# A change to a kernel

A Trainium2 kernel in raw Bass. Each change is traced through the code before it is run; then its result is given, and at the end why.

## The inputs

From the reference program:

~~~python
D_MODEL = 2048
BATCH = 1
SEQ = 256
DEPTH = 1
CHUNK = 64
Q_BLOCK = 128
N_MIXERS = 3
RMS_EPS = 1e-6
SB_HEADS = 16
SB_HEAD_DIM = D_MODEL // SB_HEADS
HG_HEADS = 16
HG_KEY_DIM = D_MODEL // HG_HEADS
HG_VAL_DIM = D_MODEL // HG_HEADS
HG_WIDTH = HG_HEADS * HG_KEY_DIM
MLA_HEADS = 16
MLA_NOPE = 128
MLA_ROPE = 64
MLA_V = 128
MLA_Q_RANK = 768
MLA_KV_RANK = 512
ROPE_THETA = 10000.0
D_FF = 4 * D_MODEL
MIX_WIDTH = D_MODEL
POOL_WIDTH = MIX_WIDTH // 2
POOL_WINDOWS = (2, 4, 8, 16)
POOL_GROUPS = len(POOL_WINDOWS)
POOL_GROUP_DIM = POOL_WIDTH // POOL_GROUPS
NSA_HEADS = 16
NSA_HEAD_DIM = (MIX_WIDTH - POOL_WIDTH) // NSA_HEADS
NSA_KV_GROUPS = 4
NSA_Q_PER_KV = NSA_HEADS // NSA_KV_GROUPS
KV_WIDTH = NSA_KV_GROUPS * NSA_HEAD_DIM
N_BRANCH = 3
CMP_BLOCK = 32
CMP_STRIDE = 16
CMP_HIDDEN = 256
SEL_BLOCK = 64
N_SEL = 8
WINDOW = 512
FORCE_SCORE = 1e4
IN_SPLITS = (POOL_WIDTH, NSA_HEADS * NSA_HEAD_DIM) + (KV_WIDTH,) * 6 + (NSA_HEADS * N_BRANCH,)
REL_BUCKETS = 32
def setup_inputs(seed=0):
    out = dict(first_inputs(seed))
    for name, value in second_inputs(seed + 1).items():
        if name != "x":
            out[name + "_2"] = value
    return out
def setup_inputs(seed=0):
    import zlib
    import numpy as np
    out = dict(_drawn_inputs(seed))
    spreads = {}
    factors = {'mix_norm_w_2': 2.977,
     'q_norm_w_2': 8.0,
     'k_norm_w_2': 8.0,
     'cmp_k_pos_2': 5.661,
     'cmp_k_b1_2': 35.467,
     'cmp_v_b1_2': 64.0,
     'pool_scale_2': 8.637,
     'ffn_norm_w_2': 16.879,
     'ple_norm_w_2': 64.0,
     'rel_bias_2': 2.975,
     'cmp_v_pos_2': 8.0}
    for name, (base, spread) in spreads.items():
        noise = np.random.default_rng([zlib.crc32(name.encode()), seed]).standard_normal(out[name].shape)
        drawn = base * np.exp(spread * noise) if base else spread * noise
        out[name] = __import__('jax').numpy.asarray(drawn.astype(out[name].dtype))
    for name, factor in factors.items():
        out[name] = (out[name] * factor).astype(out[name].dtype)
    return out
~~~

## The kernel

This version passes the check below. Parts that the changes do not touch are left out, as marked.

~~~python
from contextlib import ExitStack
import numpy as np
import concourse.bass as bass
from concourse import mybir
P = 128
F32 = mybir.dt.float32
U32 = mybir.dt.uint32
ALU = mybir.AluOpType
ACT = mybir.ActivationFunctionType
AX_X = mybir.AxisListType.X
S = 256
D = 2048
# ... lines 13 to 22 left out
G, R, DK = 4, 4, 64
CMP_L, CMP_S, CMP_H = 32, 16, 256
NCMP = S // CMP_S - CMP_L // CMP_S + 1
# ... lines 26 to 36 left out
def sums_of(jobs):
    return sum(2 if j in WIDE else 1 for j in jobs)
# ... lines 39 to 52 left out
X = {}
_n = 0
for _name, _count in _uses:
    X[_name] = _n
    _n += _count
def landed(j, q, d=0):
    return 16 * (j + 1 + (j >= J_CMP)) + 16 * d
def used(j, d=0):
    return 4 + 8 * (j + 1) + 8 * d
def win_width(n):
    return WIN_REST if WIN_BLOCKS[n] == 7 else 512
def pool_use(g):
    return X["pool"] + g - 1 if g else X["pool0"]
# ... lines 66 to 76 stand in the diff
    tri = (k >= q).astype(np.float32)
    ones = np.ones((P, P), np.float32)
    flip = (k + q == P - 1).astype(np.float32)
    strict = np.where(k < q, 0.0, NEG).astype(np.float32)
    neg = np.concatenate([strict, np.zeros((P, P), np.float32), strict], axis=1)
    iota = np.broadcast_to(np.arange(TOPK, dtype=np.float32), (P, TOPK))
    cst = np.concatenate([ident, tri, ones, flip, neg, iota], axis=1)
    band = np.zeros((S, 4, S), np.float32)
    for g, w in enumerate((2, 4, 8, 16)):
        for t in range(S):
            lo = max(t + 1 - w, 0)
            band[lo:t + 1, g, t] = np.float32(1.0) / np.float32(t + 1 - lo)
            band[t, g, t] -= 1.0
# ... lines 90 to 102 left out
def build(nc, a, out, line_dram):
    with ExitStack() as ctx:
        def sem(name):
            return ctx.enter_context(nc.semaphore(name))
# ... lines 107 to 124 left out
        big, big_at = place("big", 16384)
# ... lines 126 to 144 left out
        qnw = place("qnw", DK)[0]
        knw = place("knw", DK)[0]
# ... lines 147 to 150 left out
        nrm = place("nrm", 3 * 64)[0]
# ... lines 152 to 176 left out
        H_ = (v3(hTh, 0, 32, S), v3(hTl, 0, 32, S))
        qT, kT, V = v3(big, 0, 4, S), v3(big, 1024, 4, S), v3(big, 2048, MT, 512)
        tri_r, ones_r = sums_r[:, 0:P], sums_r[:, P:2 * P]
        sph, spl = v3(sps, 0, 4, TRI_W), v3(sps, 4 * TRI_W, 4, TRI_W)
        sphf = v3(sps[:, :].bitcast(F32), 0, 4, TRI_W)
        zm, ee, sp, at = (v3(big, 3072 + n * 1536, 4, TRI_W) for n in range(4))
        O_ = (v3(hTl, 1024, KC, S), v3(tmp_r, 0, KC, S))
        hTlf = hTl[:, :].bitcast(F32)
        U = v3(big, 0, MT, POOL_W)
        qn = big[:, 2048:4096].rearrange("p (m j r l d) -> p m j r l d", m=MT, j=2, r=R, l=2)
        qn3 = v3(big, 2048, MT * 16, DK)
        qTa = v3(big, 4096, 8, S)
        kvc = v3(big, 6144, MT, 1024)
# ... lines 190 to 196 stand in the diff
        Vcm = v3(big, 3584, G, DK)
        kcB = v3(big, 3840, 2, 2 * CPAD)
        kc2 = v3(big, 3968, 2, DK)
        flat = [tmp[:, v * 1024:(v + 1) * 1024].rearrange("p (l g c) -> p l g c", l=16, g=G) for v in range(2)]
        hid_rows = gbc[:, 1536:1792]
        mixT = v3(gbc, 0, 8, S)
        csc = big[:, 0:512].rearrange("p (l q r j c) -> p l q r j c", l=2, q=MT, r=R, j=2)
        csc3 = v3(big, 0, 32, CPAD)
        cex3 = v3(big, 512, 32, CPAD)
        Pc = big[:, 1024:2048].rearrange("p (q r g c) -> p q r g c", q=MT, r=R, g=G)
        Pc3 = v3(big, 1024, 8, P)
        sA = [v3(tmp, n * 512, 2, S) for n in range(4)]
        pA = [v3(tmp, 2048 + n * 512, 4, P) for n in range(2)] + [v3(big, 2048 + n * 512, 4, P) for n in range(2)]
        ob = v3(big, 0, MT, POOL_W)
        ot = v3(big, 3072, 8, DK)
# ... lines 212 to 234 left out
        bs = nrm[:, 0:12]
# ... lines 236 to 266 left out
        aux_evac = [sem(f"aux_evac{b}") for b in range(4)]
# ... lines 268 to 292 left out
        dve_link = sem("dve_link")
# ... lines 294 to 311 left out
        lg_done = sem("lg_done")
        s_ready = sem("s_ready")
        e_ready = sem("e_ready")
# ... lines 315 to 318 left out
        pv_done = sem("pv_done")
        o_added = sem("o_added")
# ... lines 321 to 350 left out
        def wait_aux_free(pe, k, more=0):
            if k >= 4:
                pe.wait_ge(aux_evac[k % 4], k // 4 + more)
        def wait_aux_evac(eng, k, more=0):
            eng.wait_ge(aux_evac[k % 4], k // 4 + 1 + more)
        def wait_acc_evac(eng, n, more=0):
            eng.wait_ge(acc_evac[n % 2], 2 * (n // 2) + 4 + more)
        block = ctx.enter_context(nc.Block())
        @block.sync
        def _(sp):
# ... lines 361 to 364 left out
            def job(j, w, n0, k0=0, width=512, d=0):
                rows = w.rearrange("(c p) n -> p c n", p=P)
                for q in range(4):
                    unit(j, q, v3(raw, q * 2048, 4, 512)[:, :, 0:width],
                         rows[:, k0 + 4 * q:k0 + 4 * q + 4, bass.ds(n0, width)], d=d)
            def wide_load(j, w, n0):
                rows = w.rearrange("(c p) n -> p c n", p=P)
                for q in range(4):
                    unit(j, q, v3(raw, q * 2048, 8, 256),
                         rows[:, 8 * (q % 2):8 * (q % 2) + 8, bass.ds(n0 + q // 2 * 256, 256)])
            rows = a["sb_w_qkv"].rearrange("(c p) n -> p c n", p=P)
            for n in range(NT):
                cols = slice(n * 512, n * 512 + 512)
                sp.dma_start(xr[:, :, cols], a["x"].rearrange("(m p) d -> p m d", p=P)[:, :, cols]).then_inc(x_landed[n], 16)
                unit(J_QKV, n, v3(raw, n * 2048, 4, 512), rows[:, 4 * n:4 * n + 4, 0:512])
# ... lines 380 to 391 left out
            for n in range(8):
                job(J_WIN + n, a["w_in"], WIN_BLOCKS[n] * 512, width=win_width(n))
                if n == 0:
                    for v, name in enumerate(("cmp_k_w2", "cmp_v_w2")):
                        sp.dma_start(v3(cst, P + v * P, 2, DK), a[name].rearrange("(h p) d -> p h d", p=P)
# ... lines 397 to 411 left out
            for q in range(4):
                rows = a[("cmp_k_w1", "cmp_v_w1")[q % 2]].rearrange("(l d) n -> d l n", d=DK)
                for half in range(2):
                    l0 = 16 * half + 8 * (q // 2)
                    unit(J_CMP, q, v3(raw, q * 2048, 8, CMP_H)[half * DK:(half + 1) * DK], rows[:, l0:l0 + 8, :], half == 0)
# ... lines 417 to 419 left out
            rows = a["w_out"].rearrange("(c p) n -> p c n", p=P)
            for t in range(4):
                for q in range(4):
                    n, k0 = 2 * (t % 2) + q // 2, 8 * (t // 2) + 4 * (q % 2)
                    unit(J_WOUT + t, q, v3(raw, q * 2048, 4, 512), rows[:, k0:k0 + 4, n * 512:n * 512 + 512])
# ... lines 425 to 434 left out
            rows = a["ple_w_gate"].rearrange("(c p) n -> p c n", p=P)
            for b in range(EG):
                sp.wait_ge(u_landed[GROUPS - 1][b], 16 * MT * per)
            for q in range(4):
                if q % 2 == 0:
                    sp.wait_ge(v_done[q // 2], MT * per * EG + EG)
                unit(J_GATE, q, v3(raw, q * 2048, 4, 512), rows[:, 4 * q:4 * q + 4, 0:512])
            for n in range(1, 4):
                job(J_GATE + n, a["ple_w_gate"], n * 512)
            for n in range(NT):
                for m in range(MT):
                    parts = 2 if n == NT - 1 and m == MT - 1 else 1
                    for h in range(parts):
                        cols = slice(n * 512 + h * 256, n * 512 + h * 256 + 512 // parts)
# ... lines 449 to 451 left out
        @block.scalar
        def _(act):
            links = [0]
            def link(ins):
                links[0] += 1
                ins.then_inc(act_link, 1)
                act.wait_ge(act_link, links[0])
# ... lines 459 to 466 left out
            for v, name in enumerate(("cmp_k", "cmp_v")):
                act.dma_start(tmp[88 + 2 * v:90 + 2 * v, 0:P], a[name + "_b1"].rearrange("(h p) -> h p", p=P)
                              ).then_inc(gain_landed, 16)
                for half in range(2):
                    act.dma_start(tmp[92 + 16 * v:108 + 16 * v, half * DK:(half + 1) * DK],
                                  a[name + "_pos"][16 * half:16 * half + 16, :]).then_inc(gain_landed, 16)
            act.dma_start(cst[:, P:], a["cst"][:, P:]).then_inc(cst_landed, 16)
            def squares(src, cols, sums, junk):
                for m in range(MT):
                    nc.scalar.activation(junk[m], src[:, m, cols], ACT.Square, accum_out=sums(m)).then_inc(sq_done, 1)
            def tile_squares(n, dst, junk=None):
                cols = slice(n * 512, n * 512 + 512)
# ... lines 479 to 516 left out
            act.dma_start(qnw[:, :], a["q_norm_w"].rearrange("(o d) -> o d", o=1).broadcast_to((P, DK))
                          ).then_inc(small_landed, 16)
            act.dma_start(knw[:, :], a["k_norm_w"].rearrange("(o d) -> o d", o=1).broadcast_to((P, DK))
# ... lines 520 to 596 left out
            def take_queries(u0):
                for u in range(u0, u0 + 2):
                    k = X["qt"] + u
                    act.wait_ge(aux_done, k + 1)
                    nc.scalar.copy(qTa[:, 2 * u:2 * u + 2, :], aux(k)[:, :].rearrange("p (c s) -> p c s", c=2)
                                   ).then_inc(aux_evac[k % 4], 1)
            def head_roots(n, at_, heads):
                act.wait_ge(head_ms, n + 1)
                nc.scalar.activation(nrm[:, at_ + 64:at_ + 64 + heads], nrm[:, at_:at_ + heads], ACT.Sqrt
                                     ).then_inc(head_rt, 1)
            for n in range(8):
# ... lines 608 to 617 left out
                if n < 7:
                    for hq in range(4):
                        conv(J_WIN + n + 1, hq, width=win_width(n + 1))
                        if n == 6 and hq == 0:
# ... lines 622 to 627 left out
                            opened.then_inc(aux_evac[k % 4], 1)
# ... lines 629 to 637 left out
                else:
                    for m in range(MT):
                        if blk < 2:
                            scaled_copy(U[:, m, blk * 512:blk * 512 + 512], ps[m][:, :], m).then_inc(acc_evac[n % 2], 1)
                        elif blk < 4:
                            for l in range(2):
                                q_raw = scaled_copy(qn[:, m, blk - 2, :, l, :], ps[m][:, l * 256:l * 256 + 256].rearrange(
                                    "p (r d) -> p r d", r=R), m)
# ... lines 646 to 654 left out
            nc.scalar.activation(nrm[:, 188:189], cst[:, 0:1], ACT.Gelu)
            act.wait_ge(pads_ready, 2)
            for h in range(2):
                k = X["hidt"] + h
                act.wait_ge(aux_done, k + 1)
                for v in range(2):
                    g1 = nc.scalar.activation(hc[:, v, h, :].rearrange("p (g c) -> p g c", g=G)[:, :, 0:CPAD],
                                              aux(k)[:, v * DK:(v + 1) * DK].rearrange("p (g c) -> p g c", g=G), ACT.Gelu,
                                              bias=b1c[:, 2 * v + h:2 * v + h + 1])
                g1.then_inc(aux_evac[k % 4], 1)
# ... lines 665 to 667 left out
                act.wait_ge(aux_done, k + 1)
                for c in range(2 * g, 2 * g + 2):
                    nc.scalar.activation(Ah_v[:, c, :], aux(k)[:, (c % 2) * S:(c % 2 + 1) * S], ACT.Copy,
                                         scale=psc[:, c:c + 1]).then_inc(a_hi, 1)
            pool_hi(0)
            act.wait_ge(cmp_shift, 1)
            nc.scalar.activation(cex3, cex3, ACT.Exp).then_inc(cmp_exp, 1)
            pool_hi(1)
            pool_hi(2)
            pool_hi(3)
            def wout_conv(w):
                conv(J_WOUT + w // 8, w % 8)
            def exps(u):
# ... lines 681 to 687 stand in the diff
                                         accum_out=nrm[:, sums:sums + 1]).then_inc(e_ready, 1)
            def take_turned(u):
                n = 2 * (att_unit(u)[1] + 1)
                act.wait_ge(turned, turn_use(u) + 1)
                if u >= 4:
                    act.wait_ge(pv_done, u - 3)
                nc.scalar.copy(pA[u % 4][:, 0:n, :], banks[4 + turn_use(u) % 2][:, 0:n * P].rearrange(
                    "p (n s) -> p n s", n=n)).then_inc(p_ready, 1)
            def out_hi(g):
                act.wait_ge(turned, out_turn_use(g) + 1)
                nc.scalar.copy(Ah_v[:, 8 + 2 * g:10 + 2 * g, :], banks[4 + out_turn_use(g) % 2][:, :].rearrange(
                    "p (c s) -> p c s", c=2)).then_inc(a_hi, 2)
            for w in range(4):
                wout_conv(w)
            act.wait_ge(co_done, 2)
            for n in range(2):
                nc.scalar.copy(ob[:, 0, n * 512:n * 512 + 512], banks[n][:, :]).then_inc(co_taken[0], 1)
            for s in range(40):
                if s < 32:
# ... lines 707 to 714 stand in the diff
            act.dma_start(gbc[:, :], a["ffn_norm_w"].rearrange("(o d) -> o d", o=1).broadcast_to((P, D))
                          ).then_inc(gbc_landed, 16)
            for n in range(NT):
                for w in range(20 + 4 * n, 24 + 4 * n):
                    if w < 32:
                        wout_conv(w)
                    else:
                        conv(J_WQ, w - 32)
                    if w in (25, 29):
                        take_tile("norm3", 3, n - 1)
                wait_acc_evac(act, A_WOUT + 8 + n)
                tile_squares(n, ss)
            def best_weights(block):
                act.wait_ge(best_shift, block + 1)
                m, h0, nh = blocks[block]
# ... lines 730 to 735 left out
            def take_scores(j, homes):
                for m in range(MT):
                    k = X["psc"] + 2 * j + m
                    act.wait_ge(aux_done, k + 1)
                    nc.scalar.copy(homes[m], aux(k)[:, :].rearrange("p (h k) -> p h k", h=4)).then_inc(aux_evac[k % 4], 1)
# ... lines 741 to 812 left out
            for n in range(NT):
# ... lines 814 to 823 left out
                for m in range(MT):
# ... lines 825 to 828 left out
                    if n == NT - 1 and m == MT - 1:
                        for h in range(2):
                            cols = slice(h * 256, h * 256 + 256)
# ... lines 832 to 836 left out
        @block.vector
        def _(dve):
            links = [0]
            def link(ins):
                links[0] += 1
                ins.then_inc(dve_link, 1)
                dve.wait_ge(dve_link, links[0])
            V_ = nc.vector
            def rms(n, squares):
# ... lines 846 to 849 left out
                link(V_.reciprocal(rstd[:, :], rt[:, :]))
# ... lines 851 to 863 left out
            def take_tile(name, gain, h0, n):
                for c in range(4 * n, 4 * n + 4):
# ... lines 866 to 871 left out
                    if c % 2:
                        lo.then_inc(aux_evac[k % 4], 1)
# ... lines 874 to 886 left out
            def add_tile(end, a_index, n):
                dve.wait_ge(parts_used, end)
                cols = slice(n * 512, n * 512 + 512)
# ... lines 890 to 892 left out
            def add_scaled_tile(end, a_index, n, scale):
                dve.wait_ge(parts_used, end)
                cols = slice(n * 512, n * 512 + 512)
# ... lines 896 to 898 left out
            def add_to_scaled_tile(end, a_index, n, scale):
                dve.wait_ge(parts_used, end)
                cols = slice(n * 512, n * 512 + 512)
# ... lines 902 to 908 left out
            V_.tensor_copy(gT[:, 0:16], aux(X["gain"])[:, 0:16]).then_inc(aux_evac[X["gain"] % 4], 1)
# ... lines 910 to 929 left out
            def log_weights(g):
                for h in range(4):
                    k = X["sb"] + 12 * g + 4 + h
                    dve.wait_ge(aux_done, k + 1)
                    V_.tensor_tensor(at[:, h, :], zm[:, h, :], aux(k)[:, 0:TRI_W], ALU.subtract
                                     ).then_inc(aux_evac[k % 4], 1)
            def take_outputs(g):
                for h in range(4):
                    k = X["sb"] + 12 * g + 8 + h
                    dve.wait_ge(o_hi, 4 * g + h + 1)
                    at_ = slice((4 * g + h) * S, (4 * g + h + 1) * S)
                    hi = slice(1024 + (4 * g + h) * S, 1024 + (4 * g + h + 1) * S)
                    V_.tensor_tensor(tmp_r[:, at_], aux(k)[:, 0:S], hTlf[:, hi], ALU.subtract).then_inc(aux_evac[k % 4], 1)
            def masked_logits(g):
                for h in range(4):
                    k = X["sb"] + 12 * g + h
                    dve.wait_ge(aux_done, k + 1)
                    V_.tensor_tensor(zm[:, h, :], aux(k)[:, 0:TRI_W], neg, ALU.add).then_inc(aux_evac[k % 4], 1)
            for g in range(SB_GROUPS):
# ... lines 949 to 951 left out
                rows = rbc[:, :].unsqueeze(1).broadcast_to((P, 2, S))
                def take_q(part):
                    add_halves(jq, part, big[:, 512 * part:512 * part + 512])
                    wait_acc_evac(dve, A_JOB[jq] + part)
                    V_.scalar_tensor_tensor(qT[:, 2 * part:2 * part + 2, :], qT[:, 2 * part:2 * part + 2, :], SB_SCALE, rows,
                                            ALU.mult, ALU.mult).then_inc(q_scaled, 1)
                def take_k(part):
                    add_halves(jq + 1, part, big[:, 1024 + 512 * part:1536 + 512 * part])
                    wait_acc_evac(dve, A_JOB[jq + 1] + part)
                    V_.tensor_tensor(kT[:, 2 * part:2 * part + 2, :], kT[:, 2 * part:2 * part + 2, :], rows, ALU.mult
# ... lines 962 to 970 left out
                else:
# ... lines 972 to 977 left out
                    for b in range(2):
                        V_.scalar_tensor_tensor(qT[:, 2 * b:2 * b + 2, :], banks[2 * (qa % 2) + b][:, :].rearrange(
                            "p (h s) -> p h s", h=2), SB_SCALE, rows, ALU.mult, ALU.mult).then_inc(acc_evac[qa % 2], 1)
# ... lines 981 to 1005 left out
            for half, (j1, j2, a1, a2) in enumerate(((J_W1, J_W2, A_W1, A_W2), (J_W1B, J_W2B, A_W1B, A_W2B))):
                for n in range(8):
# ... lines 1008 to 1018 left out
                    if half + n == 0:
# ... lines 1020 to 1022 left out
                        link(V_.reciprocal(rsq1[:, :], rsq1[:, :]))
                    dve.wait_ge(h_hi, 8 * half + n + 1)
                    cols = slice(n * 1024, n * 1024 + 1024)
                    V_.tensor_tensor(hTl[:, cols], h, hThf[:, cols], ALU.subtract).then_inc(h_ready, 1)
                for n in range(NT):
# ... lines 1028 to 1033 left out
                    if half:
# ... lines 1035 to 1037 left out
                        cols = slice(n * 512, n * 512 + 512)
                        for m in range(MT):
                            V_.tensor_tensor(xr[:, m, cols], xr[:, m, cols], gbc[:, cols], ALU.mult).then_inc(x2_ready, 1)
            def final_and_mix_norms():
# ... lines 1042 to 1045 left out
                link(V_.reciprocal(rfin[:, :], rt[:, :]))
# ... lines 1047 to 1052 left out
                link(V_.reciprocal(rmix[:, :], rt[:, :]))
# ... lines 1054 to 1056 left out
            def head_means(heads, at_, sq):
                link(V_.tensor_reduce(nrm[:, at_:at_ + heads], sq, AX_X, ALU.add))
                V_.tensor_scalar(nrm[:, at_:at_ + heads], nrm[:, at_:at_ + heads], 1.0 / DK, EPS, ALU.mult, ALU.add
                                 ).then_inc(head_ms, 1)
            def head_scale(t3, heads, at_, n):
                dve.wait_ge(head_rt, n + 1)
                link(V_.reciprocal(nrm[:, at_ + 128:at_ + 128 + heads], nrm[:, at_ + 64:at_ + 64 + heads]))
                r = nrm[:, at_ + 128:at_ + 128 + heads].unsqueeze(2)
                link(V_.tensor_tensor(t3, t3, r.broadcast_to((P, heads, DK)), ALU.mult))
            def flat_rows(v, pair):
                k = X["ct"] + 2 * v + pair
                dve.wait_ge(aux_done, k + 1)
                for half in range(2):
                    rows = slice(half * DK, (half + 1) * DK)
                    both = aux(k)[rows, :].rearrange("p (g s) -> p g s", g=2)[:, :, 16 * half:16 * half + 16 * NCMP]
                    for c in range(2):
                        last = V_.tensor_tensor(flat[v][rows, :, 2 * pair + c, 0:NCMP].rearrange("p l c -> p c l"),
                                                both[:, c, :].rearrange("p (c l) -> p c l", l=16),
                                                posT[v][rows, :].unsqueeze(1).broadcast_to((DK, NCMP, 16)), ALU.add)
                last.then_inc(aux_evac[k % 4], 1)
            qsq, ksq = v3(big, 0, 32, DK), v3(big, 0, 16, DK)
            for n in range(8):
                for hq in range(4, 8):
# ... lines 1080 to 1085 left out
                        head_squares(qn3, qsq)
                    if n == 2 and hq == 6:
                        head_means(32, 0, qsq)
                    if n == 3 and hq == 7:
                        for u in range(4):
                            flat_rows(u // 2, u % 2)
                    if n == 6 and hq == 4:
                        wait_acc_evac(dve, A_WIN + 3)
                        wait_acc_evac(dve, A_WIN + 4)
                        head_squares(kn3, ksq)
                    if n == 6 and hq == 5:
                        head_means(16, 32, ksq)
                    if n == 6 and hq == 7:
# ... lines 1099 to 1114 stand in the diff
                        V_.tensor_copy(gates[:, :], aux(k)[:, 0:MT * WIN_REST]).then_inc(aux_evac[k % 4], 1)
                if n < 7:
                    for hq in range(4):
                        conv(J_WIN + n + 1, hq, width=win_width(n + 1))
                        if n == 2 and hq == 0:
                            head_scale(qn3, 32, 0, 0)
                        if n == 2 and hq == 2:
                            V_.scalar_tensor_tensor(qn3, qn3, DK ** -0.5, qnw[:, :].unsqueeze(1).broadcast_to((P, 32, DK)),
                                                    ALU.mult, ALU.mult).then_inc(qk_norm, 1)
                if n == 0:
                    final_and_mix_norms()
                    dve.wait_ge(aux_done, X["line"] + 1)
                    V_.tensor_copy(gbc[0:16, 0:512], aux(X["line"])[0:16, :]).then_inc(aux_evac[X["line"] % 4], 1)
            def take_mixed(u):
                k = mixed_use(u)
                dve.wait_ge(aux_done, k + 1)
                V_.tensor_copy(mixT[:, 2 * u:2 * u + 2, :], aux(k)[:, :].rearrange("p (c s) -> p c s", c=2)
                               ).then_inc(aux_evac[k % 4], 1)
            def pool_lo(g):
# ... lines 1134 to 1139 left out
                lo.then_inc(aux_evac[k % 4], 1)
            for v in range(2):
                k = X["hid"] + v
                dve.wait_ge(aux_done, k + 1)
                V_.tensor_copy(hid_rows[v * DK:(v + 1) * DK, :], aux(k)[v * DK:(v + 1) * DK, 0:CMP_H]).then_inc(aux_evac[k % 4], 1)
# ... lines 1145 to 1149 left out
            for g in range(G):
                V_.tensor_copy(Vcm[32 * g:32 * g + NCMP, g, :], aux(k)[32 * g:32 * g + NCMP, DK:2 * DK])
            link(V_.tensor_copy(kc2[:, 0, :], aux(k)[:, 0:DK]))
# ... lines 1153 to 1155 left out
            link(V_.reciprocal(nrm[:, 176:177], nrm[:, 112:113]))
            link(V_.scalar_tensor_tensor(kc2[:, 0, :], kc2[:, 0, :], nrm[:, 176:177], knw[:, :], ALU.mult, ALU.mult))
            V_.tensor_copy(kc2[:, 1, :], kc2[:, 0, :]).then_inc(aux_evac[k % 4], 1)
# ... lines 1159 to 1165 left out
            V_.tensor_copy(kcB[0:DK, :, 0:CPAD], kc4[0:DK, :, 0, 0:CPAD])
            V_.tensor_copy(kcB[DK:P, :, CPAD:2 * CPAD], kc4[DK:P, :, 1, 0:CPAD]).then_inc(aux_evac[k % 4], 1)
# ... lines 1168 to 1171 left out
            pv = aux(k)[:, :].rearrange("p (q r j l c) -> p q r j l c", q=MT, r=R, j=2, l=2)
            for l in range(2):
                for q in range(MT):
                    off = 255 - P * q - (P - 1) + CMP_L - 1
                    for j in range(2):
                        bias = TB[:, (2 * j + l) * R:(2 * j + l) * R + R, off:off + CMP_S * (NCMP - 1) + 1:CMP_S]
                        last = V_.tensor_tensor(csc[:, l, q, :, j, 0:NCMP], pv[:, q, :, j, l, 0:NCMP], bias, ALU.add)
            last.then_inc(aux_evac[k % 4], 1)
            wait_aux_evac(dve, k)
            link(V_.tensor_reduce(nrm[:, 0:32], csc3, AX_X, ALU.max))
            mask = v3(big, 2048, 32, CPAD)
            V_.tensor_tensor(cex3, csc3, nrm[:, 0:32].unsqueeze(2).broadcast_to((P, 32, CPAD)), ALU.subtract
# ... lines 1184 to 1188 left out
            link(V_.tensor_reduce(nrm[:, 32:64], cex3, AX_X, ALU.add))
            link(V_.tensor_scalar(nrm[:, 32:64], nrm[:, 32:64], 1e-30, None, ALU.max))
            link(V_.reciprocal(nrm[:, 64:96], nrm[:, 32:64]))
            wait_aux_evac(dve, X["gr"])
            rc = nrm[:, 64:96].rearrange("p (l q r j) -> p l q r j", l=2, q=MT, r=R)
            gv = gates[:, :].rearrange("p (m j l r b) -> p m j l r b", m=MT, j=2, l=2, r=R)
# ... lines 1195 to 1200 left out
            cexv = cex3[:, :, :].rearrange("p (l q r j) c -> p l q r j c", l=2, q=MT, r=R)
            for l in range(2):
                for q in range(MT):
                    for j in range(2):
                        last = V_.tensor_tensor(Pc[:, q, :, 2 * j + l, 0:CPAD], cexv[:, l, q, :, j, :],
                                                rc[:, l, q, :, j].unsqueeze(2).broadcast_to((P, R, CPAD)), ALU.mult)
            last.then_inc(pc_ready, 1)
            pool_lo(1)
            for u in range(2):
                k = X["pct"] + u
                dve.wait_ge(aux_done, k + 1)
                V_.tensor_copy(PcT[:, 4 * u:4 * u + 4, :], aux(k)[:, :].rearrange("p (n s) -> p n s", n=4)
                               ).then_inc(aux_evac[k % 4], 1)
            pool_lo(2)
            pool_lo(3)
            def wout_conv(w):
                conv(J_WOUT + w // 8, w % 8)
            def logits(u):
                g, q, r, gq = att_unit(u)
                w = P * (q + 1)
                dve.wait_ge(lg_done, u + 1)
                if u >= 4:
                    dve.wait_ge(turned, turn_use(u - 4) + 1)
                for b in range(2):
                    last = V_.tensor_tensor_reduce(
                        out=sA[u % 4][:, b, 0:w], in0=banks[6 + u % 2][:, b * S:b * S + w], in1=TB[:, 4 * g + r, S - w:S],
                        scale=-1.0, scalar=3e38, op0=ALU.add, op1=ALU.min,
# ... lines 1228 to 1242 stand in the diff
                for b in range(2):
                    last = V_.tensor_tensor(cols, cols, ot[:, 4 * b:4 * b + 4, :].rearrange("p r d -> p (r d)"), ALU.add)
                    if b == 0:
                        link(last)
                last.then_inc(o_added, 1)
            def out_lo(g):
                dve.wait_ge(a_hi, H_MIX + 8 + 2 * g + 2)
                V_.tensor_tensor(Al_v[:, 8 + 2 * g:10 + 2 * g, :], banks[4 + out_turn_use(g) % 2][:, :].rearrange(
                    "p (c s) -> p c s", c=2), Ahf[:, 8 + 2 * g:10 + 2 * g, :], ALU.subtract).then_inc(o_split, 1)
            wout_conv(0)
            for s in range(40):
                if s < 32:
                    logits(s)
                if s % 8 == 7 and s < 32:
                    n = s // 8
                    add_to_scaled_tile(used(J_WOUT - 1) + 4 * (n + 1), A_WOUT + 2 * n, n, rfin)
                if s < 3:
                    wout_conv(s + 1)
                if s == 1:
                    dve.wait_ge(co_done, 4)
# ... lines 1263 to 1272 stand in the diff
                for w in range(20 + 4 * n, 24 + 4 * n):
                    if w < 32:
                        wout_conv(w)
                    else:
                        conv(J_WQ, w - 32)
                    if w in (25, 29):
                        take_tile("norm3", 3, H_NORM3, n - 1)
                add_tile(used(J_WOUT - 1) + 16 + 4 * (n + 1), A_WOUT + 8 + n, n)
            def best_keys(m, f0, src, work):
                fs = range(4)
                for f in fs:
                    last = V_.max(topv[m][:, f0 + f, 0:8], src[:, f, :])
# ... lines 1285 to 1296 left out
            def pair_sums(block, cand):
                m, h0, nh = blocks[block]
# ... lines 1299 to 1309 left out
            def first_pairs(block, cand, candw):
                nh = blocks[block][2]
# ... lines 1312 to 1316 left out
            def second_pairs(block, candw):
                nh = blocks[block][2]
# ... lines 1319 to 1324 left out
            def pair_keys(block, part, op, arg, res, oh):
                nh = blocks[block][2]
# ... lines 1327 to 1338 left out
            def expert_numbers(block):
                m, h0, nh = blocks[block]
# ... lines 1341 to 1347 left out
            def expert_weights(block):
                m, h0, nh = blocks[block]
                dve.wait_ge(best_exp, block + 1)
                link(V_.tensor_reduce(bs[:, HH:HH + nh], bv[:, 0:nh], AX_X, ALU.add))
                link(V_.reciprocal(bs[:, 2 * HH:2 * HH + nh], bs[:, HH:HH + nh]))
# ... lines 1353 to 1359 left out
            for u in range(4):
                k = X["skt"] + u
                dve.wait_ge(aux_done, k + 1)
                V_.tensor_copy(skT[:, 4 * u:4 * u + 4, :], aux(k)[:, :].rearrange("p (n s) -> p n s", n=4)
                               ).then_inc(aux_evac[k % 4], 1)
# ... lines 1365 to 1389 left out
            def route(step):
                block, piece = step // 8 + 1, step % 8
                m, h0, nh = blocks[block]
                work, cand, candw, oh = late
                scores = scr[0] if block == 3 else scr[1 + m]
                if block == 1:
# ... lines 1396 to 1401 left out
                if piece == 2:
                    pair_sums(block, cand)
                elif piece == 3:
                    first_pairs(block, cand, candw)
                elif piece == 4:
                    second_pairs(block, candw)
                elif piece == 5:
                    pair_keys(block, 0, ALU.logical_shift_right, 4, i1, oh)
                elif piece == 6:
                    pair_keys(block, 1, ALU.bitwise_and, 15, i2, oh)
                    expert_numbers(block)
                elif piece == 7:
                    expert_weights(block)
# ... lines 1415 to 1441 left out
            def sums_out(m):
                dve.wait_ge(v_done[GROUPS - 1], EG * (m + 1) * per + EG)
                for n in range(NT):
                    cols = slice(n * 512, n * 512 + 512)
# ... lines 1446 to 1454 left out
            def final_factor(m):
                dve.wait_ge(rt_ready, 5 + m)
                V_.reciprocal(r4[:, m:m + 1], rt[:, m:m + 1]).then_inc(r4_ready, 1)
# ... lines 1458 to 1521 left out
            for n in range(NT):
# ... lines 1523 to 1528 left out
                for m in range(MT):
                    if n == NT - 1 and m == MT - 1:
                        for h in range(2):
                            dve.wait_ge(last_gates, h + 1)
                            s = sg[n % 2][m][:, h * 256:h * 256 + 256]
                            cols = slice(n * 512 + h * 256, n * 512 + h * 256 + 256)
# ... lines 1535 to 1539 left out
                    cols = slice(n * 512, n * 512 + 512)
                    link(V_.tensor_tensor(s, s, pp[m][:, cols], ALU.mult))
                    V_.tensor_tensor(xf[m][:, cols], xf[m][:, cols], s, ALU.add).then_inc(out_ready, 1)
        @block.tensor
        def _(pe):
            def acc_free(n, more):
                pe.wait_ge(acc_evac[n % 2], 2 * (n // 2) + 2 + more)
            def rows_job(j, n, x=None, width=512, first=True, last=True, k0=0, jd=0, am=0,
# ... lines 1548 to 1551 left out
                for hq in range(8):
# ... lines 1553 to 1556 left out
                    for c in range(2):
                        kc = k0 + 2 * hq + c
                        for m in range(MT):
                            o = banks[2 * (n % 2) + m][:, 0:width]
                            ms_ = slice(m * P, (m + 1) * P)
# ... lines 1562 to 1567 left out
            def cols_job(j, n, jd=0, am=0, before=None):
                acc_free(n, am)
                xh, xl = A_
                for hq in range(8):
# ... lines 1572 to 1575 left out
                    for c in range(2):
                        kc = 2 * hq + c
                        for b in range(4):
                            o = banks[2 * (n % 2) + b // 2][:, (b % 2) * S:(b % 2 + 1) * S]
                            bs_ = slice(b * P, (b + 1) * P)
# ... lines 1581 to 1587 left out
            def wide_job(j, n, before=None):
                for hq in range(8):
# ... lines 1590 to 1595 left out
                    for c in range(4):
                        kc = 4 * s + c
                        for b in range(2):
                            o = banks[2 * ((n + part) % 2) + b]
                            bs_ = slice(b * P, (b + 1) * P)
# ... lines 1601 to 1791 left out
            for l in range(16):
                for v in range(2):
# ... lines 1794 to 1796 left out
                    mm = nc.tensor.matmul(aux(X["hid"] + v)[v * DK:(v + 1) * DK, 0:CMP_H],
# ... lines 1798 to 1806 left out
            w2c = [v3(cst, P + v * P, 2, DK) for v in range(2)]
# ... lines 1808 to 1830 left out
            for v in range(2):
                for h in range(2):
                    mm = nc.tensor.matmul(aux(k)[:, v * DK:(v + 1) * DK], hc[:, v, h, :], w2c[v][:, h, :],
# ... lines 1834 to 1854 left out
            for n in range(MT * R * 2):
                q, r, j = n // (2 * R), n // 2 % R, n % 2
                mm = nc.tensor.matmul(aux(k)[:, n * 2 * CPAD:(n + 1) * 2 * CPAD], qTa[:, 4 * j + r, q * P:(q + 1) * P],
                                      kcB[:, j, :], start=True, stop=True)
            mm.then_inc(aux_done, 1)
            wait_aux_evac(pe, X["mixed2"] + 1)
            for g in range(1, 4):
                pooled(g)
            pe.wait_ge(aux_done, pool_use(3) + 1)
            pe.sem_inc(parts_used, 8)
            pe.wait_ge(pc_ready, 1)
            for q in range(MT):
                k = X["pct"] + q
                wait_aux_free(pe, k)
                turn(k, [(r * P, Pc3[:, 4 * q + r, :]) for r in range(R)])
# ... lines 1870 to 1880 stand in the diff
                    out4 = banks[2 * q + n][:, :].rearrange("p (g r d) -> p g r d", g=2, r=R)
                    for r in range(R):
                        mm = nc.tensor.matmul(out4[:, :, r, :], PcT[:, R * q + r, :], Vcm[:, 2 * n:2 * n + 2, :],
                                              start=True, stop=True)
# ... lines 1885 to 1890 stand in the diff
                    return
                for g in range(4):
                    if out_turn_use(g) == t - 2:
                        pe.wait_ge(o_split, g + 1)
                        return
                for u in range(32):
                    if turn_use(u) == t - 2:
                        pe.wait_ge(p_ready, u + 1)
            def att_turn(u):
                q = att_unit(u)[1]
                t = turn_use(u)
                pe.wait_ge(e_ready, 2 * (u + 1))
                turn_bank_free(t)
                for b in range(2):
                    for k in range(q + 1):
                        n = b * (q + 1) + k
                        mm = nc.tensor.transpose(banks[4 + t % 2][:, n * P:(n + 1) * P], sA[u % 4][:, b, k * P:(k + 1) * P],
                                                 ident)
                mm.then_inc(turned, 1)
            def out_turn(g):
                t = out_turn_use(g)
                pe.wait_ge(o_added, 2 * g + 2)
                turn_bank_free(t)
                for c in range(2):
                    for m in range(MT):
                        n = 2 * c + m
                        mm = nc.tensor.transpose(banks[4 + t % 2][:, n * P:(n + 1) * P],
                                                 ob[:, m, (2 * g + c) * P:(2 * g + c + 1) * P], flip)
                mm.then_inc(turned, 1)
            def att_values(u):
                g, q, r, gq = att_unit(u)
                pe.wait_ge(p_ready, u + 1)
                if r == 0 and gq < 2:
                    pe.wait_ge(co_taken[1], gq + 1)
                elif r == 0:
                    pe.wait_ge(o_added, gq - 1)
                for b in range(2):
                    o = banks[2 + gq % 2][:, b * S + r * DK:b * S + (r + 1) * DK]
                    for k in range(q + 1):
                        mm = nc.tensor.matmul(o, pA[u % 4][:, b * (q + 1) + k, :], vn[:, b, k, g * DK:(g + 1) * DK],
                                              start=k == 0, stop=k == q)
                mm.then_inc(pv_done, 1)
            def wout_part(w, blocks_=(0, 1)):
                j, hq, s = J_WOUT + w // 8, w % 8, w % 4
                half, n = w // 16, w // 4 % 4
                a_index = A_WOUT + (2 * n if half == 0 else 8 + n)
                if s == 0 and 0 in blocks_:
                    acc_free(a_index, 0)
                    if w == 0:
                        pe.wait_ge(co_taken[0], 2)
                if half:
                    pe.wait_ge(o_split, s + 1)
                pe.wait_ge(split_done, 8 * j + hq + 9)
                for c in blocks_:
                    kc = 8 * half + 2 * s + c
                    for m in range(MT):
                        o = banks[2 * (a_index % 2) + m][:, :]
                        ms_ = slice(m * P, (m + 1) * P)
                        nc.tensor.matmul(o, Ah_v[:, kc, ms_], whv[s][:, c, :], start=s == 0 and c == 0, stop=False)
                        nc.tensor.matmul(o, Ah_v[:, kc, ms_], wlv[s][:, c, :], start=False, stop=False)
                        mm = nc.tensor.matmul(o, Al_v[:, kc, ms_], whv[s][:, c, :], start=False, stop=s == 3 and c == 1)
# ... lines 1952 to 1973 stand in the diff
                if w in (22, 26):
                    n = (w - 22) // 4
                    wait_acc_evac(pe, A_WOUT + 8 + n)
                    turn_tile("norm3", n)
                wout_part(w)
            def key_scores(j):
                wait_acc_evac(pe, A_WQ + j)
                for m in range(MT):
                    k = X["psc"] + 2 * j + m
                    wait_aux_free(pe, k)
                    for f in range(4):
                        mm = nc.tensor.matmul(aux(k)[:, f * P:(f + 1) * P], qp[j % 2][:, f, m * P:(m + 1) * P],
                                              skT[:, 4 * j + f, :], start=True, stop=True)
# ... lines 1987 to 2064 left out
            def gate_part(n, hq, m):
                for c in range(2):
                    kc, s = 2 * hq + c, hq % 4
                    o = banks[2 * ((A_GATE + n) % 2) + m][:, :]
                    ms_ = slice(m * P, (m + 1) * P)
# ... lines 2070 to 2100 left out
        @block.gpsimd
# ... lines 2102 to 2216 left out
~~~

## The check

Each version is built for the chip and then run in the instruction-level simulator with its race detector on. The run must end, and the outputs must be finite and agree with the reference within bounds. A version can fail by a data race, a semaphore race, a deadlock, NaN or inf, wrong values, a read of memory that it has not written, or a refusal by the build. The simulator fills memory that was never written with NaN and refuses most reads of bytes that still belong to an earlier tile. The race detector takes semaphore waits and drains, with what follows from them, as order. Queue order serves between TensorE's matmuls and transposes, except in the row-tile case below; on another engine it does not order a compute instruction's write after an earlier compute instruction's read, whatever the distance. It also counts as data races, when nothing orders them, two engines on one PSUM bank and 32-partition quadrant, reads included; two matmuls from different row tiles of one tiling mode into one bank and quadrant; and two Pool instructions in which different Q7 cores both read or both write the same 16 partitions, the cores being counted from each operand's start partition. A wait on an engine's compute instruction covers its earlier compute instructions. Most reads of SBUF or PSUM bytes last written under another tensor's name are refused, padding included.

## Change 1, to the kernel above

~~~diff
--- before.py
+++ after.py
@@ -66,11 +66,13 @@
 def mixed_use(u):
     return X[f"mixed{u}"] if u < 2 else X["mixed2"] + u - 2
 def att_unit(u):
-    return u // 8, u // 4 % 2, u % 4, u // 4
+    block = u // 8
+    return 2 * (block // 2) + u % 2, block % 2, u % 8 // 2, 2 * block + u % 2
+OUT_STEPS = (20, 21, 36, 37)
 def turn_use(u):
-    return u + max(0, (u - 4) // 8)
+    return u + sum(s < u + 2 for s in OUT_STEPS)
 def out_turn_use(g):
-    return turn_use(min(8 * g + 11, 31)) + 1
+    return min(OUT_STEPS[g] - 2, 31) + 1 + g
 def host_constants():
     k, q = np.arange(P)[:, None], np.arange(P)[None, :]
     ident = (k == q).astype(np.float32)
@@ -190,7 +192,7 @@
         kn = big[:, 7168:8192].rearrange("p (b m c) -> p b m c", b=2, m=MT)
         kn3 = v3(big, 7168, 16, DK)
         vn = big[:, 8192:9216].rearrange("p (b m c) -> p b m c", b=2, m=MT)
-        kz = [big[:, o:o + 1024].rearrange("p (b j s) -> p b j s", b=2, j=2) for o in (9216, 6144)]
+        kk = big[:, 6144:7168].rearrange("p (b j s) -> p b j s", b=2, j=2)
         TB = v3(big, 10240, 16, TRI_W)
         gw = big[0:WIN_REST, 1536:1792]
         hc = big[:, 3072:3584].rearrange("p (v h c) -> p v h c", v=2, h=2)
@@ -681,7 +683,7 @@
                 g, q, r, gq = att_unit(u)
                 act.wait_ge(s_ready, u + 1)
                 for b in range(2):
-                    sums = 8 + 8 * (gq % 2) + 4 * b + r
+                    sums = 8 + 8 * (gq % 4) + 4 * b + r
                     nrm_max = 2 * (u % 4) + b
                     nc.scalar.activation(sA[u % 4][:, b, 0:P * (q + 1)], sA[u % 4][:, b, 0:P * (q + 1)], ACT.Exp,
                                          scale=-1.0, bias=nrm[:, nrm_max:nrm_max + 1],
@@ -707,8 +709,8 @@
                     exps(s)
                 if 2 <= s < 34:
                     take_turned(s - 2)
-                if s >= 13 and (s - 13) % 8 == 0:
-                    out_hi((s - 13) // 8)
+                if s in OUT_STEPS:
+                    out_hi(OUT_STEPS.index(s))
                 if s >= 3 and s % 2 and s < 35:
                     wout_conv(4 + (s - 3) // 2)
             act.wait_ge(o_split, 4)
@@ -1099,16 +1101,12 @@
                         head_scale(kn3, 16, 32, 1)
                         V_.tensor_tensor(kn3, kn3, knw[:, :].unsqueeze(1).broadcast_to((P, 16, DK)), ALU.mult
                                          ).then_inc(qk_norm, 1)
-                    if n == 5 and hq == 6:
-                        V_.memset(big[0:DK, 6144:7168], 0.0)
                     if n == 7 and hq == 6:
-                        V_.memset(big[DK:P, 9216:10240], 0.0)
                         for u in range(2):
                             k = X["kt"] + u
                             dve.wait_ge(aux_done, k + 1)
                             both = aux(k)[:, :].rearrange("p (j s) -> p j s", j=2)
-                            V_.tensor_copy(kz[0][0:DK, u, :, :], both[0:DK])
-                            V_.tensor_copy(kz[1][DK:P, u, :, :], both[DK:P]).then_inc(aux_evac[k % 4], 1)
+                            V_.tensor_copy(kk[:, u, :, :], both).then_inc(aux_evac[k % 4], 1)
                     if n == 7 and hq == 7:
                         k = X["gr"]
                         dve.wait_ge(aux_done, k + 1)
@@ -1228,15 +1226,16 @@
                         accum_out=nrm[:, 2 * (u % 4) + b:2 * (u % 4) + b + 1])
                 last.then_inc(s_ready, 1)
             def group_out(gq):
-                g, q = gq // 2, gq % 2
-                c = nrm[:, 24 + 8 * (gq % 2):32 + 8 * (gq % 2)]
-                dve.wait_ge(e_ready, 8 * (gq + 1))
-                link(V_.reciprocal(c, nrm[:, 8 + 8 * (gq % 2):16 + 8 * (gq % 2)]))
+                last_unit = 8 * (gq // 2) + 6 + gq % 2
+                g, q = att_unit(last_unit)[0:2]
+                c = nrm[:, 40 + 8 * (gq % 4):48 + 8 * (gq % 4)]
+                dve.wait_ge(e_ready, 2 * (last_unit + 1))
+                link(V_.reciprocal(c, nrm[:, 8 + 8 * (gq % 4):16 + 8 * (gq % 4)]))
                 g0 = q * WIN_REST + 12 * g
                 gate = gates[:, g0:g0 + 12].rearrange("p (r t) -> p t r", t=3)[:, 1:3, :]
                 c2 = c.rearrange("p (b r) -> p b r", b=2)
                 link(V_.tensor_tensor(c2, c2, gate, ALU.mult))
-                dve.wait_ge(pv_done, 4 * gq + 4)
+                dve.wait_ge(pv_done, last_unit + 1)
                 link(V_.tensor_tensor(ot, banks[2 + gq % 2][:, :].rearrange("p (n d) -> p n d", n=8),
                                       c.unsqueeze(2).broadcast_to((P, 8, DK)), ALU.mult))
                 cols = ob[:, q, 256 * g:256 * g + 256]
@@ -1263,10 +1262,10 @@
                     for n in range(2):
                         V_.tensor_copy(ob[:, 1, n * 512:n * 512 + 512], banks[2 + n][:, :]).then_inc(co_taken[1], 1)
                     dve.wait_ge(co_taken[0], 2)
-                if s >= 7 and (s - 7) % 4 == 0 and s < 36:
-                    group_out((s - 7) // 4)
-                if s >= 14 and (s - 14) % 8 == 0:
-                    out_lo((s - 14) // 8)
+                if 10 <= s < 36 and (s - 10) % 8 < 2:
+                    group_out(2 * ((s - 10) // 8) + (s - 10) % 8)
+                if s - 1 in OUT_STEPS:
+                    out_lo(OUT_STEPS.index(s - 1))
                 if s >= 3 and s % 2 and s < 35:
                     wout_conv(4 + (s - 3) // 2)
             for n in range(NT):
@@ -1870,11 +1869,10 @@
             def att_logits(u):
                 g, q, r, gq = att_unit(u)
                 w = P * (q + 1)
-                if u >= 2:
-                    pe.wait_ge(s_ready, u - 1)
+                rows = slice(g % 2 * DK, (g % 2 + 1) * DK)
                 both = banks[6 + u % 2][:, :].rearrange("p (b s) -> p b s", b=2)
-                nc.tensor.matmul(both[:, :, 0:w], qTa[:, R * (g // 2) + r, q * P:(q + 1) * P],
-                                 kz[g % 2][:, :, g // 2, 0:w], start=True, stop=True).then_inc(lg_done, 1)
+                nc.tensor.matmul(both[:, :, 0:w], qTa[rows, R * (g // 2) + r, q * P:(q + 1) * P],
+                                 kk[rows, :, g // 2, 0:w], start=True, stop=True).then_inc(lg_done, 1)
             for q in range(MT):
                 wait_aux_evac(pe, X["pct"] + q)
                 for n in range(2):
@@ -1885,6 +1883,7 @@
                     mm.then_inc(co_done, 1)
             for u in range(2):
                 wait_aux_evac(pe, pool_use(2 + u))
+            for u in range(2):
                 att_logits(u)
             def turn_bank_free(t):
                 if t < 2:
@@ -1952,22 +1951,26 @@
                 if 1 in blocks_:
                     mm.then_inc(parts_used, 1)
             for s in range(40):
-                if 2 <= s < 32:
+                if 2 <= s < 32 and s % 2 == 0:
+                    pe.wait_ge(s_ready, s)
                     att_logits(s)
+                    att_logits(s + 1)
                 if 2 <= s < 34:
                     att_turn(s - 2)
-                if s == 37:
-                    wout_part(16)
-                    wout_part(17)
-                if s >= 13 and (s - 13) % 8 == 0:
-                    out_turn((s - 13) // 8)
-                if 3 <= s < 35:
+                if s in (36, 37):
+                    wout_part(s - 20)
+                if s in OUT_STEPS:
+                    out_turn(OUT_STEPS.index(s))
+                values_last = s % 8 in (3, 4)
+                if 3 <= s < 35 and not values_last:
                     att_values(s - 3)
                 if s < 32 and s % 8 == 0:
                     wout_part(s // 2)
                 elif s < 32 and s % 8 < 7:
                     half_part = s % 8 + 1
                     wout_part(s // 8 * 4 + half_part // 2, (half_part % 2,))
+                if 3 <= s < 35 and values_last:
+                    att_values(s - 3)
             pe.wait_ge(o_added, 8)
             pe.sem_inc(acc_evac[1], 8)
             for w in range(18, 32):
~~~

### Trace

1. Hunks in order:
- `att_unit`, `OUT_STEPS`, `turn_use` and `out_turn_use` get a new unit order and new uses of banks 4/5.
- `kz` becomes `kk` at `big[6144:7168]`.
- ACT: `sums` columns in `nrm` now go by `gq % 4`. `out_hi` moves to the steps 20, 21, 36, 37.
- DVE: two memsets go and the `kt` copies go to `kk`. `group_out` gets a new `last_unit`, new `c` columns and new waits on `e_ready` and `pv_done`. It runs at steps 10, 11, 18, 19, 26, 27, 34, 35, and `out_lo` runs at 21, 22, 37, 38.
- PE: `att_logits` takes 64 rows, its wait moves to the loop, and both evacuation waits precede the first pair. The main loop is reordered.

2. Unit map by hand.
- u=0: g=0, q=0, r=0, gq=0.
- u=1: g=1, gq=1.
- u=8: g=0, q=1, gq=2.
- u=9: g=1, gq=3.
- u=30: block 3, g=2, q=1, r=3, gq=6.
- u=31: g=3, q=1, r=3, gq=7.

So group g=0 is complete after gq 0 and 2, g=1 after 1 and 3, g=2 after 4 and 6, and g=3 after 5 and 7. `last_unit` gives 6, 7, 14, 15, 22, 23, 30, 31, each the r=3 unit of its gq. The map is consistent.

3. Turn numbering. `turn_use(18)=18`, `out_turn_use(0)=18+1+0=19`, `turn_use(19)=20`, `out_turn_use(1)=19+1+1=21`, `turn_use(20)=22`, `turn_use(31)=33`, and the last two are 34 and 35. PE issues att_turn(18), out_turn(0), att_turn(19), out_turn(1), att_turn(20), and so on to out_turn(2) and out_turn(3). `turned` rises in that same order. The numbering holds.

4. New `kk` operand. `V_.tensor_copy(kk[:, u, :, :], both)` writes all 128 partitions for u=0,1, covering 1024 columns. The old code read both halves of the same aux bank, so the source is full. The old `kz[1]` already covered 6144:7168 in this phase, and its upper half was written at this same step. The matmul takes `qTa[rows]` and `kk[rows]` from the same start, 0 or 64, with K=64. Even g uses partitions 0-63 and odd g uses 64-127, as the old zero-padded halves did. The dropped zeros contributed nothing.

5. Could the two row tiles meet in one PSUM bank? `banks[6 + u % 2]` and g%2 = u%2, so bank 6 gets only row tile 0 and bank 7 only row tile 64. The TensorE page of the Trainium skill lets different row groups run concurrently, and here the banks differ. For reuse, at s=20 `pe.wait_ge(s_ready, s)` waits for 20, which means logits(19), and logits(18) with it. Both banks have been read. The first pair follows both `wait_aux_evac` calls. Closed.

6. `nrm` columns. Maxima take 0:8, sums take 8 + 8*(0..3) up to 40, and c takes 40:72; the tile has 192. gq=4 reuses the sums of gq=0. exps(16) follows `s_ready` 17, and logits(16) comes after group_out(0) on DVE at s=10, so its reciprocal read is covered. `ot` is rewritten by group_out(3) one step after group_out(2) read it. The `link` on the reciprocal waits for DVE's earlier instructions, which closes that write after read.

7. Is there a deadlock around the group boundary? group_out(0) at DVE s=10 wants `pv_done` 7, which is att_values(6) on PE at s=9. att_values(8) at PE s=11 wants `o_added` 1, which is group_out(0). DVE at s=10 first needs `lg_done` 11, issued by PE at s=10 before any wait on `o_added`. group_out(1) wants 8, from PE s=10, and att_values(9) at s=12 wants `o_added` 2. For the turns, out_turn(1) has t=21 and waits `o_split` 1, from out_lo(0) at DVE s=21, whose `a_hi` comes from ACT s=20. att_turn(21) has t=23 and waits `o_split` 2, from DVE s=22, whose logits(22) has its bank from PE s=22. No cycle appears.

8. `out_turn` keeps `pe.wait_ge(o_added, 2 * g + 2)`, but step 2 changed which groups complete g. `group_out` ends in `last.then_inc(o_added, 1)`, one per gq in order. Does out_turn(0) see gq=2? The wait is for 2, while gq=2 is increment 3. At PE s=20, however, `s_ready` 20 was waited earlier in the same step. logits(19) runs at DVE s=19, after group_out(2) at s=18, and a wait on it covers the earlier DVE instructions. out_turn(0) is safe through that line. out_turn(1) waits for 4, which is gq=3 itself.

9. The same question for out_turn(2) at s=36. It reads `ob[:, m, (2 * g + c) * P:...]`, columns 512:768, for m=0 and 1. The m=1 half is written by group_out(6), with g=2, q=1, at DVE s=34, which is increment 7. The wait is for 6, so group_out(5) satisfies it. Other PE waits before it:
- The last `s_ready` wait is 30, at s=30.
- att_turn(31) waits `e_ready` 64, through logits(31) at DVE s=31.
- att_values(31) waits `p_ready` 32, an ACT copy that itself waits only on `turned` and `pv_done`.
- att_values(30) waits `o_added` 5 only when r==0, which it is not.
- wout_part(16) waits `o_split` 1 (DVE s=21) and `split_done` for w=16, whose DVE conversion is at s=27. Its `acc_free` concerns the tile before it in those banks, added at DVE s=31.
- `turn_bank_free(34)` finds t-2=32, u=30, and waits `p_ready` 31.

None reaches DVE s=34. Nothing on the DVE side makes group_out(6) wait for out_turn(2) either. The adds into `ob[:, 1, 512:768]` and PE's transposing read are unordered.

10. out_turn(3) waits for 8, so it is safe, and the final `pe.wait_ge(o_added, 8)` comes too late for g=2. `att_values` at r=0 waits gq-1: gq=6 waits 5, so group_out(4) has left bank 2. That one holds.

11. Weighing. The numbering, row tiles, scratch columns and waits without cycles close. One gap remains: out_turn(2) waits on six added groups where its data need seven. It is unordered whatever the timing, and a detector that goes by waits should report it. If the read came first, stale partial outputs would also follow, but the race ranks first. The forecast is a data race on `ob` between VectorE and TensorE.

Verdict before the run: it fails with a data race (chance of passing: 5 in 100).

### Result

The version failed with a data race.

~~~text
RaceCondition: Single-core race (core 0)
WRITE(big_57) without proper synchronization with prior op READ(big_57) which is PE instruction #7050, but this WRITE is only synchronized with PE instructions through #7032.
Prior Instruction I-14501 :  PE Matmult out=[dt.float32@bank4_set+128:[[512, 128], [1, 128]]] in=[dt.float32@cst_64_set+384:[[912, 128], [1, 128]], dt.float32@big_57_set+1536:[[16384, 128], [1, 128]]] start_tensor_calc=True stop_tensor_calc=True is_transpose=True tile_size=(128, 128) tile_position=(0, 0) 
Current Instruction I-5028 : DVE TensorTensor wait:S[dve_link]>=58 out=[dt.float32@big_57_set+1536:[[16384, 128], [1, 256]]] in=[dt.float32@big_57_set+1536:[[16384, 128], [1, 256]], dt.float32@big_57_set+3072:[[16384, 128], [1, 256]]] op=AluOpType.add  update:S[dve_link]++1
~~~

## Trying a fix

Step 9 found it. The PE read at `big_57` +1536 into bank4 +128 is out_turn(2)'s m=1 transpose; the DVE add, 256 wide, is group_out(6)'s. `o_added` must reach 7 there, and 3 for out_turn(0), which step 8 found covered only by another wait.

~~~diff
--- before.py
+++ after.py
@@ -1909,5 +1909,5 @@
             def out_turn(g):
                 t = out_turn_use(g)
-                pe.wait_ge(o_added, 2 * g + 2)
+                pe.wait_ge(o_added, 4 * (g // 2) + g % 2 + 3)
                 turn_bank_free(t)
                 for c in range(2):
~~~

The waits become 3, 4, 7 and 8, so each turn follows both group_out calls of its g. The main risk is a deadlock: group_out(6) at DVE step 34 needs `pv_done` 31, which att_values(30) gives at PE step 33, before out_turn(2) at step 36. For g=0 the added wait is already implied. A second fault behind the reported race stays possible, chiefly in the row tiles or left-out lines. Chance of passing: 88 in 100.

The patched version passed the check.

The run confirms the patched wait: no race is reported and no deadlock arises, though the patched version was not run on a chip. It cures the fault and keeps the change's order of units, steps and row tiles. For g=1 and g=3 the formula gives the old 4 and 8. For g=0 it asks for an order that another wait already gave, so the run does not prove that part alone. No other printed place needs mending.

## Why change 1 failed

The rule, from the check and the message, is that when two engines touch the same bytes and at least one writes them, an order is needed that waits or drains, with what follows from them, give. Before the change `2 * g + 2` was exact, since group g was then gq 2g and 2g+1.

A chip could give wrong values: the Trainium skill's overview page says that engines run in parallel and meet only through semaphores. The transpose can take rows without the last group's contribution.

The trace in hindsight. Step 9 decided it, and its finding holds: six increments awaited, seven needed, and no other wait it lists reaches DVE s=34.

Step 8's account of g=0 holds as well. There the count was short too, and `pe.wait_ge(s_ready, s)` at s=20 covered `group_out(2)` at s=18. The patched version waits for 3 directly.

Step 9's `split_done` item rests partly on the left-out body of `conv`; the message confirms that nothing there ordered the pair. The patched version's pass settles the doubts of steps 5, 6 and 7 on row tiles, `nrm` columns and deadlock for the simulator only.

To carry over. When a change permutes the order in which groups are finished, recompute every counted wait whose threshold stands for particular groups, and check it for each group, because another wait may cover one group and not the next.
